# A change to a kernel

A Trainium2 kernel in Tile for eight cores. Each change is traced through the code before it is run; then its result is given, and at the end why.

## The inputs

From the reference program:

~~~python
D_MODEL = 1024
BATCH = 1
SEQ = 1024
DEPTH = 2
N_A_LAYERS = DEPTH // 2
N_B_LAYERS = DEPTH - N_A_LAYERS
CHUNK = 128
A_WIDTH = 2 * D_MODEL
A_GROUPS = 8
A_GROUP_CH = A_WIDTH // A_GROUPS
HEAD_DIM = 64
N_Q_HEADS = D_MODEL // HEAD_DIM
N_KV_HEADS = 4
Q_PER_KV = N_Q_HEADS // N_KV_HEADS
B_WIDTH = N_Q_HEADS * HEAD_DIM
KV_WIDTH = N_KV_HEADS * HEAD_DIM
WINDOW = 128
BLOCK = 128
EPS = 1e-6
kernel_name = "yoco_gmlp_swa_sink_hybrid"
_drawn_inputs = setup_float32
def setup_float32(seed: int = 0) -> dict:
    key = jax.random.key(0)
    ks = jax.random.split(key, 20)
    f32 = jnp.float32
    nrm = lambda k, shape, scale: jax.random.normal(k, shape, f32) * scale
    x = jax.random.normal(ks[0], (BATCH, SEQ, D_MODEL), f32)
    a_w_in = nrm(ks[1], (N_A_LAYERS, D_MODEL, 3 * A_WIDTH), D_MODEL ** -0.5)
    a_ln_g = 1.0 + nrm(ks[2], (N_A_LAYERS, A_WIDTH), 0.05)
    a_ln_b = nrm(ks[3], (N_A_LAYERS, A_WIDTH), 0.02)
    a_w_s = nrm(ks[4], (N_A_LAYERS, A_GROUPS, CHUNK, CHUNK), CHUNK ** -0.5)
    a_b_s = 1.0 + nrm(ks[5], (N_A_LAYERS, A_GROUPS, CHUNK), 0.1)
    a_w_out = nrm(ks[6], (N_A_LAYERS, A_WIDTH, D_MODEL), A_WIDTH ** -0.5)
    a_pre_g = 1.0 + nrm(ks[7], (N_A_LAYERS, D_MODEL), 0.05)
    a_post_g = 1.0 + nrm(ks[8], (N_A_LAYERS, D_MODEL), 0.05)
    kv_norm_g = 1.0 + nrm(ks[9], (D_MODEL,), 0.05)
    w_k = nrm(ks[10], (D_MODEL, KV_WIDTH), D_MODEL ** -0.5)
    w_v = nrm(ks[11], (D_MODEL, KV_WIDTH), D_MODEL ** -0.5)
    b_w_in = nrm(ks[12], (N_B_LAYERS, D_MODEL, 2 * B_WIDTH), D_MODEL ** -0.5)
    b_sinks = nrm(ks[13], (N_B_LAYERS, N_Q_HEADS), 0.5)
    b_w_out = nrm(ks[14], (N_B_LAYERS, B_WIDTH, D_MODEL), B_WIDTH ** -0.5)
    b_pre_g = 1.0 + nrm(ks[15], (N_B_LAYERS, D_MODEL), 0.05)
    b_post_g = 1.0 + nrm(ks[16], (N_B_LAYERS, D_MODEL), 0.05)
    return {"x": x, "a_w_in": a_w_in, "a_ln_g": a_ln_g, "a_ln_b": a_ln_b, "a_w_s": a_w_s,
            "a_b_s": a_b_s, "a_w_out": a_w_out, "a_pre_g": a_pre_g, "a_post_g": a_post_g,
            "kv_norm_g": kv_norm_g, "w_k": w_k, "w_v": w_v, "b_w_in": b_w_in, "b_sinks": b_sinks,
            "b_w_out": b_w_out, "b_pre_g": b_pre_g, "b_post_g": b_post_g}
def setup_float32(seed=0):
    import zlib
    import numpy as np
    out = dict(_drawn_inputs(seed))
    spreads = {}
    factors = {'a_ln_b': 5.672}
    for name, (base, spread) in spreads.items():
        noise = np.random.default_rng([zlib.crc32(name.encode()), seed]).standard_normal(out[name].shape)
        drawn = base * np.exp(spread * noise) if base else spread * noise
        out[name] = __import__('jax').numpy.asarray(drawn.astype(out[name].dtype))
    for name, factor in factors.items():
        out[name] = (out[name] * factor).astype(out[name].dtype)
    return out
def setup_inputs():
    return {k: jnp.asarray(v).astype(jnp.bfloat16) for k, v in setup_float32(0).items()}
~~~

## The kernel

This version passes the check below. Parts that the changes do not touch are left out, as marked.

~~~python
from contextlib import ExitStack
import numpy as np
import ml_dtypes
import concourse.bass as bass
from concourse import mybir
from concourse.libnrt import (
    PhysicalAddress,
    get_dma_mask_from_physical,
    logical_to_physical_core_id,
)
AF = mybir.ActivationFunctionType
ALU = mybir.AluOpType
AX = mybir.AxisListType
BF = mybir.dt.bfloat16
F32 = mybir.dt.float32
I16 = mybir.dt.int16
PE = mybir.EngineType.PE
POOL = mybir.EngineType.Pool
DVE = mybir.EngineType.DVE
ACT = mybir.EngineType.Activation
P = 128
D = 1024
KT = 8
EPS = 1e-6
DEPTH = 4
NH = 16
SLOPES = [2.0 ** (-8.0 * (h + 1) / NH) for h in range(NH)]
BIG = 1.0e30
FIN = ((0, 256), (256, 768))
GROUPS = (((1, 2), (4, 5, 6), (3,), (7,)), ((1,), (2,), (4,), (5, 6), (3,), (7,)))
def input_shard_spec():
    return {"x": (None, ("core_a", "core_b"), None)}
# ... lines 33 to 35 left out
    ident = (t == c).astype(np.float32)
# ... lines 37 to 40 left out
    first = np.where(c <= t, t - c, BIG).astype(np.float32)
# ... lines 42 to 49 left out
def kernel(tc, ins, outs):
# ... lines 51 to 64 left out
    ):
        pb_cm = tc.psum_pool(name="pb", bufs=4)
        pb = pb_cm.__enter__()
        base = sp.tile([P, 3 * P], BF, name="base")
        x_pair = sp.tile([P, 2, D], BF, name="x_pair")
        nc.sync.dma_start(out=x_pair[:, 0, :], in_=x_d[0, 0:P, :])
        nc.scalar.dma_start(out=base[:], in_=base_d[:, :])
        gr = sp.tile([40, P], BF, name="gr")
# ... lines 73 to 83 left out
        st_peer = sp.tile([P, 4], F32, name="st_peer")
        y_recv = sp.tile([P, D], BF, name="y_recv")
        k_prev = sp.tile([P, 256], BF, name="k_prev")
        v_prev = sp.tile([P, 256], BF, name="v_prev")
        gath = [
            [
                sp.tile([P, len(g), FIN[c][1]], BF, name=f"gath{c}{g[0]}")
# ... lines 91 to 102 left out
        ) as cc:
# ... lines 104 to 148 left out
            def n_eng(a, b):
                return 16 if (a // 4) == (b // 4) else 8
            big = []
            def ld(out, in_):
                inst = nc.sync.dma_start(out=out, in_=in_)
                ins_ = inst.ins
                if len(big) >= DEPTH:
                    tc.add_manual_dep(
# ... lines 157 to 164 left out
            wv = wp.tile([P, KT, D], BF, tag="w0", name="wv")
            wu = wp.tile([P, KT, D], BF, tag="w1", name="wu")
            wz = wp.tile([P, KT, D], BF, tag="w2", name="wz")
            w_in_k = w_in_d[0].rearrange("(k p) n -> p k n", p=P)
            def ld_v(k):
                nc.sync.dma_start(
                    out=wv[:, k, :],
                    in_=w_in_k[:, k, bass.ds(half * D + 2 * D, D)],
                )
# ... lines 174 to 186 left out
            ws = sp.tile([P, 4, P], BF, name="ws")
            bs = sp.tile([P, 4, P], BF, name="bs")
            rows = sp.tile([P, 4], F32, name="rows")
# ... lines 190 to 200 left out
            def ld_u(f):
                ld(
                    wu[:, :, bass.ts(f, 256)],
                    w_in_k[:, :, bass.ds(half * D + f * 256, 256)],
                )
            def ld_z(f):
                ld(
                    wz[:, :, bass.ts(f, 256)],
                    w_in_k[:, :, bass.ds(half * D + 4 * D + f * 256, 256)],
                )
# ... lines 211 to 220 left out
            wo = wp.tile([P, KT, D], BF, name="wo")
# ... lines 222 to 224 left out
            gpa = sp.tile([P, D], BF, name="gpa")
            gpb = sp.tile([P, D], BF, name="gpb")
            ld(gpa[:], ins["a_post_g"][0].partition_broadcast(P))
            ld(gpb[:], ins["b_post_g"][0].partition_broadcast(P))
            wkv = wp.tile([P, KT, 512], BF, name="wkv")
# ... lines 230 to 235 left out
            dist = sp.tile([P, P], BF, name="dist")
            sink = sp.tile([P, NH], BF, name="sink")
# ... lines 238 to 242 left out
            wq = wp.tile([P, KT, D], BF, tag="w0", name="wq")
            wzb = wp.tile([P, KT, D], BF, tag="w1", name="wzb")
            b_in_k = ins["b_w_in"][0].rearrange("(k p) n -> p k n", p=P)
            def ld_b(w, o, c, load):
                for q in range(4):
                    ks = slice(2 * q, 2 * q + 2)
                    load(w[:, ks, bass.ts(c, 512)], b_in_k[:, ks, bass.ds(o + c * 512, 512)])
            ld_b(wq, 0, 0, ld)
            ld_b(wq, 0, 1, ld)
            ld_b(wzb, D, 0, ld)
            wob = wp.tile([P, KT, D], BF, tag="w2", name="wob")
            wob_k = ins["b_w_out"][0].rearrange("(k p) n -> p k n", p=P)
            def ld_late(after):
                def load(out, in_):
                    tc.add_manual_dep(
                        nc.sync.dma_start(out=out, in_=in_).ins,
                        after.name,
                        mybir.DependencyInfo(
                            mybir.DependencyClass.Sync, mybir.DependencyReason.DATA
                        ),
                        reason="leave the queues to the exchange",
                    )
                ld_b(wzb, D, 1, load)
                for k in range(KT):
                    load(wob[:, k, :], wob_k[:, k, :])
            ident = base[:, 0:P]
            triu = base[:, P : 2 * P]
            prevm = base[:, 2 * P : 3 * P]
            neghalf = sp.tile([P, 2], F32, name="neghalf")
            nc.vector.memset(neghalf[:], -0.5)
            ones_b = sp.tile([P, P], BF, name="ones_b")
            nc.gpsimd.memset(ones_b[:], 1.0)
            order = tc.manual_schedule(engines={PE, DVE, ACT, POOL})
            order.__enter__()
            tiny = sp.tile([P, 4], F32, name="tiny")
            warm = sp.tile([P, 512], BF, name="warm")
# ... lines 279 to 281 left out
            def keep_warm(ps, n, cols=512):
                for _ in range(n):
                    nc.tensor.matmul(
                        ps,
                        warm[:, 0:P],
                        warm[:, 0:cols],
                        start=True,
                        stop=True,
                        skip_group_check=True,
                    )
            wm = pb.tile([P, 512], F32, tag="b", name="wm")
            keep_warm(wm[:], 6)
            gains = sp.tile([P, 40], F32, name="gains")
            gps = pb.tile([P, 32], BF, tag="b", name="gps")
            nc.tensor.transpose(gps[:, 0:8], gr[0:8, :], ident[0:8, 0:8])
            nc.vector.tensor_copy(gains[:, 0:8], gps[:, 0:8])
            ssx = sp.tile([P, 2], F32, name="ssx")
            rstd_x = sp.tile([P, 2], F32, name="rstd_x")
            msx = sp.tile([P, 2], F32, name="msx")
            xTg = sp.tile([P, KT, 2, P], BF, tag="xs", name="xTg")
            v_sb = [sp.tile([P, D], BF, name=f"v_sb{i}") for i in range(2)]
            vps = [
                [pa.tile([P, 512], F32, tag="ac"[i], name=f"vps{i}{c}") for c in range(2)]
                for i in range(2)
            ]
            def x_prep(i, xt):
                sq = rp.tile([P, D], BF, tag="sq", name="sq")
                nc.scalar.activation(sq[:], xt, AF.Square, accum_out=ssx[:, i : i + 1])
                for q in range(2):
                    xps = pb.tile([P, 4, P], BF, tag="b", name="xps")
                    for k in range(4):
                        nc.tensor.transpose(xps[:, k, :], xt[:, bass.ts(q * 4 + k, P)], ident)
                    nc.vector.tensor_tensor(
                        xTg[:, q * 4 : q * 4 + 4, i, :],
                        xps[:],
                        gains[:, q * 4 : q * 4 + 4].unsqueeze(2).to_broadcast([P, 4, P]),
                        ALU.mult,
                    )
            def v_mm(k, i, c):
                nc.tensor.matmul(
                    vps[i][c][:],
                    xTg[:, k, i, :],
                    wv[:, k, bass.ts(c, 512)],
                    start=(k == 0),
                    stop=(k == KT - 1),
                )
            def v_k(k, i):
                for c in range(2):
                    v_mm(k, i, c)
            x_prep(0, x_pair[:, 0, :])
            x_prep(1, x_pair[:, 1, :])
            v_k(0, 0)
            nc.vector.tensor_scalar(msx[:], ssx[:], 1.0 / D, EPS, ALU.mult, ALU.add)
            nc.gpsimd.tensor_tensor(rstd_x[:], msx[:], neghalf[:], ALU.pow)
            ssxe = sp.tile([P, 1], F32, name="ssxe")
            nc.vector.tensor_copy(ssxe[:], msx[:, bass.ds(half_v, 1)])
            v_k(1, 0)
            v_k(0, 1)
# ... lines 340 to 344 left out
            rbc = pb.tile([P, 2, P], F32, tag="b", name="rbc")
            r_hi = sp.tile([P, 2], BF, name="r_hi")
            nc.vector.tensor_copy(r_hi[:], rstd_x[:])
            r_hf = sp.tile([P, 4], F32, name="r_hf")
            nc.vector.tensor_copy(r_hf[:, 0:2], r_hi[:])
            nc.vector.tensor_tensor(r_hf[:, 2:4], rstd_x[:], r_hf[:, 0:2], ALU.subtract)
            dgx = sp.tile([P, 2, 2, P], BF, name="dgx")
            for u in range(2):
                for i in range(2):
                    nc.vector.tensor_scalar_mul(
                        dgx[:, u, i, :], ident, r_hf[:, 2 * u + i : 2 * u + i + 1]
                    )
            for u in range(2):
                nc.tensor.matmul(
                    rbc[:].rearrange("p i t -> p (i t)"),
                    ones_b[:],
                    dgx[:, u].rearrange("p i t -> p (i t)"),
                    start=(u == 0),
                    stop=(u == 1),
                )
            hT = sp.tile([P, KT, 2, P], BF, tag="hh", name="hT")
            for i, slot in ((0, half_v), (1, other_v)):
                for q in range(2):
                    ks = slice(4 * q, 4 * q + 4)
                    nc.vector.tensor_tensor(
                        hT[:, ks, bass.ds(slot, 1), :].rearrange("p k o t -> p k (o t)"),
                        xTg[:, ks, i, :],
                        rbc[:, i, :].unsqueeze(1).to_broadcast([P, 4, P]),
                        ALU.mult,
                    )
            v_k(4, 0)
            v_k(4, 1)
            gps2 = pb.tile([P, 40], BF, tag="b", name="gps2")
            nc.tensor.transpose(gps2[:, 0:40], gr[0:40, :], ident[0:40, 0:40])
            nc.vector.tensor_copy(gains[:, 8:40], gps2[:, 8:40])
            bhalf = sp.tile([P, 8], F32, name="bhalf")
            nc.gpsimd.tensor_scalar_mul(bhalf[:], gains[:, 32:40], 0.5)
            ghalf = sp.tile([P, 8], F32, name="ghalf")
            nc.gpsimd.tensor_scalar_mul(ghalf[:], gains[:, 8:16], 0.5)
            v_k(5, 0)
            v_k(5, 1)
            wcT = sp.tile([P, 4, P], BF, name="wcT")
            wps = pb.tile([P, 4, P], BF, tag="b", name="wps")
            for g in range(4):
                nc.tensor.transpose(wps[:, g, :], ws[:, g, :], ident)
            nc.vector.tensor_tensor(
                wcT[:], wps[:], triu.unsqueeze(1).to_broadcast([P, 4, P]), ALU.mult
            )
            stats = sp.tile([P, 2, 2, 6], F32, name="stats")
            st_send = sp.tile([P, 4], F32, name="st_send")
# ... lines 395 to 398 left out
            for i in range(2):
                for c in range(2):
                    nc.scalar.activation(
                        v_sb[i][:, bass.ts(c, 512)],
                        vps[i][c][:],
                        AF.Gelu_apprx_tanh,
                        scale=rstd_x[:, i : i + 1],
                    )
                    nc.vector.bn_stats(stats[:, i, c, :], v_sb[i][:, bass.ts(c, 512)])
                sti = stats[:, i, :, :].rearrange("p c s -> p (c s)")
                nc.vector.bn_aggr(st_send[:, 2 * i : 2 * i + 2], sti)
# ... lines 410 to 414 left out
            x_own = sp.tile([P, D], BF, name="x_own")
            nc.vector.tensor_copy(
                x_own[:], x_pair[:, bass.ds(half_v, 1), :].rearrange("p o d -> p (o d)")
            )
            uzs = {}
            def uz_mm(w, f2, name):
                ps = pb.tile([P, 2, 256], F32, tag="b", name=name)
                for j in range(2):
                    f = 2 * f2 + j
                    for k in range(KT):
                        nc.tensor.matmul(
                            ps[:, j, :],
                            w[:, k, bass.ts(f, P)],
                            hT[:, k, :, :].rearrange("p i t -> p (i t)"),
                            start=(k == 0),
# ... lines 430 to 432 left out
            def u_part(f2):
                ups = uz_mm(wu, f2, "ups")
                u_sb = rp.tile([P, 2, 256], BF, tag="u_sb", bufs=4, name="u_sb")
                nc.scalar.activation(u_sb[:], ups[:], AF.Gelu_apprx_tanh)
                uzs[f2] = [u_sb]
            def z_part(f2):
                zps = uz_mm(wz, f2, "zps")
                t_sb = rp.tile([P, 2, 256], BF, tag="t_sb", name="t_sb")
                nc.scalar.activation(t_sb[:], zps[:], AF.Tanh, scale=0.5)
                a_sb = rp.tile([P, 2, 256], BF, tag="a_sb", bufs=4, name="a_sb")
                nc.vector.scalar_tensor_tensor(
                    a_sb[:], t_sb[:], 1.0, zps[:], ALU.add, ALU.mult
                )
                uzs[f2].append(a_sb)
            rps = pb.tile([P, 4, P], F32, tag="b", name="rps")
            nc.tensor.matmul(
                rps[:].rearrange("p g t -> p (g t)"),
                ones_b[:],
                wcT[:].rearrange("p g t -> p (g t)"),
                start=True,
                stop=True,
            )
            bsh = sp.tile([P, 4, P], F32, name="bsh")
            nc.gpsimd.tensor_scalar_mul(bsh[:], bs[:], 0.5)
            u_part(0)
            corr = sp.tile([P, KT, P], F32, tag="cf", name="corr")
            for f in range(KT):
                nc.vector.scalar_tensor_tensor(
# ... lines 461 to 463 left out
                    bsh[:, f // 2, :],
                    ALU.mult,
                    ALU.add,
                )
            z_part(0)
            st_m = sp.tile([P, 2], F32, name="st_m")
            st_d = sp.tile([P, 2], F32, name="st_d")
            st_v = sp.tile([P, 2], F32, name="st_v")
            ln_r = sp.tile([P, 2], F32, name="ln_r")
            ln_b = sp.tile([P, 2], F32, name="ln_b")
            nc.vector.tensor_tensor(st_d[:], st_send[:, 0:4:2], st_peer[:, 0:4:2], ALU.subtract)
            nc.vector.tensor_tensor(st_v[:], st_send[:, 1:4:2], st_peer[:, 1:4:2], ALU.add)
            nc.vector.tensor_tensor(st_d[:], st_d[:], st_d[:], ALU.mult)
            nc.vector.tensor_tensor(st_m[:], st_send[:, 0:4:2], st_peer[:, 0:4:2], ALU.add)
            nc.vector.scalar_tensor_tensor(
                st_v[:], st_d[:], 0.5, st_v[:], ALU.mult, ALU.add
            )
            nc.vector.tensor_scalar(st_v[:], st_v[:], 0.5, EPS, ALU.mult, ALU.add)
            nc.gpsimd.tensor_tensor(ln_r[:], st_v[:], neghalf[:], ALU.pow)
            u_part(1)
            nc.vector.scalar_tensor_tensor(
                ln_b[:], st_m[:], -0.5, ln_r[:], ALU.mult, ALU.mult
            )
            vh = sp.tile([P, 2, D], BF, tag="hv", name="vh")
            for i, slot in ((0, half_v), (1, other_v)):
                nc.vector.tensor_scalar(
# ... lines 490 to 492 left out
                    ln_b[:, i : i + 1],
                    ALU.mult,
                    ALU.add,
                )
            s_sb = sp.tile([P, KT, 2, P], BF, tag="xs", name="s_sb")
            def spatial(q):
                sps = pa.tile([P, 2, 2, P], F32, tag="a", name="sps")
                for j in range(2):
                    f = 2 * q + j
                    for i in range(2):
                        nc.tensor.matmul(
                            sps[:, j, i, :],
                            vh[:, i, bass.ts(f, P)],
                            wcT[:, q, :],
                            start=True,
                            stop=True,
                        )
                for j in range(2):
                    f = 2 * q + j
                    nc.vector.scalar_tensor_tensor(
# ... lines 513 to 515 left out
                        corr[:, f, :].unsqueeze(1).to_broadcast([P, 2, P]),
                        ALU.mult,
                        ALU.add,
                    )
            y_t = [sp.tile([P, KT, P], BF, name=f"y_t{i}") for i in range(2)]
            def us_part(f2):
                us = rp.tile([P, 2, 256], BF, tag="us", name="us")
                nc.vector.tensor_tensor(
                    us[:],
                    uzs[f2][0][:],
                    s_sb[:, 2 * f2 : 2 * f2 + 2, :, :].rearrange("p j i t -> p j (i t)"),
                    ALU.mult,
                )
                uzs[f2].append(us)
            def y_part(f2, i):
                u_sb, a_sb, us = uzs[f2]
                nc.vector.tensor_tensor(
                    y_t[i][:, 2 * f2 : 2 * f2 + 2, :],
                    us[:, :, bass.ts(i, P)],
                    a_sb[:, :, bass.ts(i, P)],
                    ALU.mult,
                )
            def yprod(f2):
                us_part(f2)
                y_part(f2, 1)
# ... lines 541 to 559 left out
            distw = sp.tile([P, KT, P], BF, name="distw")
            for p in range(KT):
                nc.gpsimd.tensor_scalar_mul(distw[:, p, :], dist[:], 2.0**-p)
            nc.scalar.activation(tiny[:, 0:1], tiny[:, 1:2], AF.Sqrt)
            gpa32 = sp.tile([P, D], BF, name="gpa32")
            nc.vector.tensor_scalar_mul(gpa32[:], gpa[:], 32.0)
            gpb32 = sp.tile([P, D], BF, name="gpb32")
            nc.vector.tensor_scalar_mul(gpb32[:], gpb[:], 32.0)
            nsink = sp.tile([P, NH], F32, name="nsink")
            nc.vector.tensor_scalar_mul(nsink[:], sink[:], -1.0)
            lg = sp.tile([P, NH, P + 2], F32, name="lg")
            nc.vector.tensor_copy(lg[:, :, P], nsink[:])
            ppy = [pa.tile([P, 512], F32, tag="c", name=f"ppy{c}") for c in range(2)]
            cols = [(0, 512), (512, 512)]
            zcols = [(256 * c, 256) for c in range(4)]
            ssy = sp.tile([P, 8], F32, name="ssy")
            yg = sp.tile([P, D], BF, name="yg")
            y_out = sp.tile([P, D], BF, name="y_out")
            hps = [pb.tile([P, 4, P], F32, tag="b", name=f"hps{q}") for q in range(2)]
            def y_mm(ps, i, c0, n, fs, last):
                for f in fs:
                    nc.tensor.matmul(
                        ps[:, 0:n],
                        y_t[i][:, f, :],
                        wo[:, f, bass.ds(c0, n)],
                        start=(f == 0),
                        stop=(f == last),
                    )
            y_mm(ppy[0], 1, 0, 512, range(0, 6), 7)
            y_mm(ppy[1], 1, 512, 512, range(0, 6), 7)
            y_mm(ppy[0], 1, 0, 512, range(6, 8), 7)
            y_mm(ppy[1], 1, 512, 512, range(6, 8), 7)
            nc.scalar.copy(y_out[:, 0:512], ppy[0][:])
            nc.vector.tensor_copy(y_out[:, 512:1024], ppy[1][:])
            send(1, lambda r: [(r ^ 1, y_recv[:], y_out[:])], lambda r: [(1, 16, y_recv[:])])
            yps = [
                pa.tile([P, 512], F32, tag="a", name="yps0"),
                pa.tile([P, 512], F32, tag="a", name="yps1"),
                pa.tile([P, 512], F32, tag="c", name="yps2"),
                pa.tile([P, 512], F32, tag="c", name="yps3"),
            ]
            ycols = [(0, 256), (256, 256), (512, 384), (896, 128)]
            yap = [yps[i][:, 0:n] for i, (c0, n) in enumerate(ycols)]
            def ss_part(ps, acc):
                n = ps.shape[1]
                sqy = rp.tile([P, 512], BF, tag="sq", name="sqy")
                nc.scalar.activation(sqy[:, 0:n], ps, AF.Square, accum_out=acc)
            def root(a, bias, name, scale=1.0):
                r = sp.tile([P, 2], F32, name=name)
                nc.scalar.activation(r[:, 1:2], a, AF.Sqrt, bias=bias, scale=scale)
                return r
            def inverse(r):
                nc.vector.reciprocal(r[:, 0:1], r[:, 1:2])
            def g_part(dst, ps, g, c0):
                n = ps.shape[1]
                nc.vector.tensor_tensor(
                    dst[:, bass.ds(c0, n)], ps, g[:, bass.ds(c0, n)], ALU.mult
                )
            yy = sp.tile([P, 4], F32, name="yy")
            xy = sp.tile([P, 4], F32, name="xy")
            def yy_part(i):
                c0, n = cols[i]
                junk = rp.tile([P, 512], BF, tag="sq", name="junk")
                nc.scalar.activation(
                    junk[:, 0:n],
                    yg[:, bass.ds(c0, n)],
                    AF.Square,
                    scale=1.0 / 32.0,
                    accum_out=yy[:, i : i + 1],
                )
            def xy_reduce(i, n_acc):
                c0, n = cols[i]
                xyp = rp.tile([P, 512], BF, tag="sqx", bufs=3, name="xyp")
                nc.vector.tensor_tensor_reduce(
                    xyp[:, 0:n],
                    x_own[:, bass.ds(c0, n)],
                    yg[:, bass.ds(c0, n)],
                    2.0 / D,
                    xy[:, n_acc - 1 : n_acc] if n_acc else 0.0,
                    ALU.mult,
                    ALU.add,
                    xy[:, n_acc : n_acc + 1],
                )
            def y_add(i):
                c0, n = ycols[i]
                nc.tensor.matmul(
                    yap[i], ident, y_recv[:, bass.ds(c0, n)], start=False, stop=True
                )
            y_mm(yps[0], 0, 0, 256, range(KT), -1)
            y_mm(yps[1], 0, 256, 256, range(KT), -1)
            y_mm(yps[2], 0, 512, 384, range(5), -1)
            y_add(0)
            y_add(1)
            y_mm(yps[2], 0, 512, 384, range(5, KT), -1)
            y_add(2)
            g_part(yg, yap[0], gpa32, 0)
            ss_part(yap[1], ssy[:, 1:2])
            ss_part(yap[0], ssy[:, 0:1])
            g_part(yg, yap[1], gpa32, 256)
            nc.gpsimd.tensor_scalar(
                ssy[:, 4:5], ssy[:, 0:1], ssy[:, 1:2], D * EPS, ALU.add, ALU.add
            )
            xy_reduce(0, 0)
            ss_part(yap[2], ssy[:, 2:3])
            g_part(yg, yap[2], gpa32, 512)
            nc.gpsimd.tensor_tensor(ssy[:, 5:6], ssy[:, 2:3], ssy[:, 4:5], ALU.add)
            y_mm(yps[3], 0, 896, 128, range(KT), -1)
            y_add(3)
            ss_part(yap[3], ssy[:, 3:4])
            ry = root(ssy[:, 3:4], ssy[:, 5:6], "ry")
            yy_part(0)
            g_part(yg, yap[3], gpa32, 896)
            inverse(ry)
            dgy = sp.tile([P, P], BF, name="dgy")
            nc.vector.tensor_scalar_mul(dgy[:], ident, ry[:, 0:1])
            yy_part(1)
            xy_reduce(1, 1)
            for k in range(KT):
                nc.tensor.matmul(
                    hps[k // 4][:, k % 4, :],
                    x_own[:, bass.ts(k, P)],
                    ident,
                    start=(k % 4 == 0),
                    stop=False,
                    skip_group_check=True,
                )
            keep = pb.tile([P, 512], F32, tag="b", name="keep")
            keep_warm(keep[:], 2)
            for q in (1, 0):
                for j in range(4):
                    k = q * 4 + j
                    nc.tensor.matmul(
                        hps[q][:, j, :],
                        yg[:, bass.ts(k, P)],
                        dgy[:],
                        start=False,
                        stop=True,
                        skip_group_check=True,
                    )
            keep_warm(keep[:], 1)
            hkq = sp.tile([P, 2, KT, P], BF, tag="hh", name="hkq")
            hTk = hkq[:, 0]
            hTq = hkq[:, 1]
            def hk_pair(k):
                nc.vector.tensor_tensor(
                    hTk[:, k : k + 2, :],
                    hps[0][:, k : k + 2, :],
                    gains[:, 16 + k : 18 + k].unsqueeze(2).to_broadcast([P, 2, P]),
                    ALU.mult,
                )
            def hq_part(q):
                for j in range(4):
                    k = q * 4 + j
                    nc.scalar.activation(
                        hTq[:, k, :], hps[q][:, j, :], AF.Copy, scale=gains[:, 24 + k : 25 + k]
                    )
            hk_pair(0)
            hk_pair(2)
            for k in range(4, 8):
                nc.scalar.activation(
                    hTk[:, k, :], hps[1][:, k - 4, :], AF.Copy, scale=gains[:, 16 + k : 17 + k]
                )
            ssh = sp.tile([P, 4], F32, name="ssh")
            nc.gpsimd.tensor_tensor(ssh[:, 0:1], yy[:, 0:1], yy[:, 1:2], ALU.add)
            nc.gpsimd.tensor_scalar(
                ssh[:, 1:2], ssh[:, 0:1], ry[:, 0:1], xy[:, 1:2], ALU.mult, ALU.add
            )
            rh32 = root(ssh[:, 1:2], ssxe[:, 0:1], "rh32", ry[:, 0:1])
            hq_part(1)
            nc.vector.tensor_tensor(
                hTq[:, 0:4, :],
                hps[0][:],
                gains[:, 24:28].unsqueeze(2).to_broadcast([P, 4, P]),
                ALU.mult,
            )
            inverse(rh32)
            kps2 = pa.tile([P, 256], F32, tag="a", name="kps2")
            vps2 = pa.tile([P, 256], F32, tag="a", name="vps2")
            def kv_mm(c, ps, ks):
                for k in ks:
                    nc.tensor.matmul(
                        ps[:],
                        hTk[:, k, :],
                        wkv[:, k, bass.ts(c, 256)],
                        start=(k == 4),
                        stop=(k == 7),
                    )
            kv_mm(0, kps2, (4, 5, 0, 1, 6, 2, 3, 7))
            kv_mm(1, vps2, (4, 5, 0, 1))
            k_own = sp.tile([P, 256], BF, name="k_own")
            v_own = sp.tile([P, 256], BF, name="v_own")
            nc.vector.tensor_scalar_mul(k_own[:], kps2[:], rh32[:, 0:1])
            send(
                2,
                lambda r: [((r + 1) % 8, k_prev[:], k_own[:])],
                lambda r: [(2, n_eng(r, (r + 7) % 8), k_prev[:])],
            )
            rh16 = sp.tile([P, 1], F32, name="rh16")
            nc.gpsimd.tensor_scalar_mul(rh16[:], rh32[:, 0:1], 0.5)
            srh = sp.tile([P, 2], F32, name="srh")
            nc.gpsimd.tensor_scalar_mul(srh[:], rows[:, 0:2], rh32[:, 0:1])
            dist_r = sp.tile([P, KT, P], F32, tag="xs", name="dist_r")
            nc.gpsimd.tensor_scalar_mul(dist_r[:, 4:8, :], distw[:, 4:8, :], rh32[:, 1:2])
            h1 = sp.tile([P, D], BF, name="h1")
            def h1_part(c):
                return nc.vector.scalar_tensor_tensor(
                    h1[:, bass.ts(c, 512)],
                    yg[:, bass.ts(c, 512)],
                    ry[:, 0:1],
                    x_own[:, bass.ts(c, 512)],
                    ALU.mult,
                    ALU.add,
                )
            qT = sp.tile([P, KT, P], BF, name="qT")
            def q_mm(b, qps, js):
                for j in js:
                    p = b * 4 + j
                    for k in range(KT):
                        nc.tensor.matmul(
                            qps[:, j, :],
                            wq[:, k, bass.ts(p, P)],
                            hTq[:, k, :],
                            start=(k == 0),
                            stop=(k == KT - 1),
                        )
            def q_out(b, qps, j0, n):
                nc.scalar.activation(
                    qT[:, b * 4 + j0 : b * 4 + j0 + n, :],
                    qps[:, j0 : j0 + n, :],
                    AF.Copy,
                    scale=rows[:, 2:3],
                )
            kT = sp.tile([P, 4, 2, P], BF, name="kT")
            vd = sp.tile([P, 256], BF, name="vd")
            def kt_part(src, u):
                kps = pt.tile([P, 4, P], BF, tag="t", name="kps")
                for j in range(4):
                    for u2 in range(2):
                        nc.tensor.transpose(
                            kps[u2 * 64 : u2 * 64 + 64, j, :], src[:, bass.ts(j, 64)], ident
                        )
                nc.vector.tensor_copy(kT[:, :, u, :], kps[:])
            sz = sp.tile([P, NH, 64], BF, name="sz")
            def z_mm(c, zp, ks):
                for k in ks:
                    nc.tensor.matmul(
                        zp[:],
                        hTq[:, k, :],
                        wzb[:, k, bass.ts(c, 512)],
                        start=(k == 0),
                        stop=(k == KT - 1),
                    )
            tzs = {}
            def z_tanh(c, zp):
                tzs[c] = rp.tile([P, 512], BF, tag="tz", name="tz")
                nc.scalar.activation(tzs[c][:], zp[:], AF.Tanh, scale=rh16[:, 0:1])
            def z_out(c, zp, a=0, b=8):
                nc.vector.scalar_tensor_tensor(
                    sz[:, c * 8 + a : c * 8 + b, :].rearrange("p h d -> p (h d)"),
                    tzs[c][:, 64 * a : 64 * b],
                    1.0,
                    zp[:, 64 * a : 64 * b],
                    ALU.add,
                    ALU.mult,
                )
            negm = sp.tile([P, NH], F32, name="negm")
            den = sp.tile([P, NH], F32, name="den")
            rr = sp.tile([P, NH], F32, name="rr")
            pm_mask = prevm.bitcast(I16).unsqueeze(1).to_broadcast([P, 2, P])
            y2 = sp.tile([P, D], BF, name="y2")
            y2T = sp.tile([P, KT, P], BF, name="y2T")
            pexp = sp.tile([P, NH, P + 2], BF, name="pexp")
            szr = sp.tile([P, NH, 64], BF, name="szr")
            pTs = {}
            pb_cm.__exit__(None, None, None)
            pt = es.enter_context(tc.psum_pool(name="pt", bufs=4))
            def att_qk(j):
                att = [
                    pt.tile([P, 2, 2, P], F32, tag="t", name=f"att{par}") for par in range(2)
                ]
                for i in range(2):
                    for par in range(2):
                        ps = slice(par * 64, par * 64 + 64)
                        nc.tensor.matmul(
                            att[par][:, i, :, :].rearrange("p u t -> p (u t)"),
                            qT[ps, 2 * j + i, :],
                            kT[ps, j, :, :].rearrange("p u t -> p (u t)"),
                            start=True,
                            stop=True,
                            skip_group_check=True,
                        )
                return att
            def att_cp(att):
                for a in att:
                    nc.vector.copy_predicated(a[:, :, 0, :], pm_mask, a[:, :, 1, :])
            def att_min(j, att, n):
                i, par = n // 2, n % 2
                h = 4 * j + n
                nc.vector.tensor_tensor_reduce(
# ... lines 859 to 862 left out
                    nsink[:, h : h + 1],
                    ALU.add,
                    ALU.min,
                    negm[:, h : h + 1],
                )
            def att_exp(h):
                nc.scalar.activation(
                    pexp[:, h, 0 : P + 1],
                    lg[:, h, 0 : P + 1],
                    AF.Exp,
                    bias=negm[:, h : h + 1],
                    scale=-1.0,
                    accum_out=den[:, h : h + 1],
                )
            def att_mins(j, att):
                for n in range(4):
                    att_min(j, att, n)
            def att_exps(h0, n=4):
                for h in range(h0, h0 + n):
                    att_exp(h)
            def att_rr(h0, n=4):
                hb = slice(h0, h0 + n)
                nc.vector.reciprocal(rr[:, hb], den[:, hb])
            def att_sz(h0, n=4):
                hb = slice(h0, h0 + n)
                nc.gpsimd.tensor_tensor(
                    szr[:, hb, :],
                    sz[:, hb, :],
                    rr[:, hb].unsqueeze(2).to_broadcast([P, n, 64]),
                    ALU.mult,
                )
            def att_pt(h0, js=range(4), ptp=None):
                if ptp is None:
                    ptp = pa.tile([P, 4, P], BF, tag="c", name="ptp")
                for i in js:
                    nc.tensor.transpose(ptp[:, i, :], pexp[:, h0 + i, 0:P], ident)
                pTs[h0] = ptp
            def att_pte(h0, copy, n=4):
                pT = rp.tile([P, 4, P], BF, tag="pT", bufs=4, name="pT")
                copy(pT[:, 0:n, :], pTs[h0][:, 0:n, :])
                pTs[h0] = pT
            def att_mask(h0, eng, n=4):
                pTo = rp.tile([P, 4, P], BF, tag="pTo", bufs=4, name="pTo")
                eng.tensor_tensor(
                    pTo[:, 0:n, :],
                    pTs[h0][:, 0:n, :],
                    triu.unsqueeze(1).to_broadcast([P, n, P]),
                    ALU.mult,
                )
                pTs[h0] = (pTs[h0], pTo)
            def att_o(h0, ot=None, parts=(0, 1)):
                pT, pTo = pTs[h0] if 1 in parts else (pTs[h0], None)
                j = h0 // 4
                if ot is None:
                    ot = pa.tile([P, 512], F32, tag="c", name="ot")
                ops = ot[:, 0:256].rearrange("p (h d) -> p h d", h=4)
                if 0 in parts:
                    for i in range(4):
                        nc.tensor.matmul(
                            ops[:, i, :],
                            pT[:, i, :],
                            v_prev[:, bass.ts(j, 64)],
                            start=(i == 0),
                            stop=False,
                            skip_group_check=True,
                        )
                if 1 in parts:
                    for i in range(4):
                        nc.tensor.matmul(
                            ops[:, i, :],
                            pTo[:, i, :],
                            vd[:, j * 64 : j * 64 + 64],
                            start=False,
                            stop=True,
                            skip_group_check=True,
                        )
                    pTs[h0] = ot
                return ot
            def att_y(h0, n=4):
                nc.vector.scalar_tensor_tensor(
                    y2[:, 64 * h0 : 64 * (h0 + n)],
                    pTs[h0][:, 0 : 64 * n],
                    rh16[:, 0:1],
                    szr[:, h0 : h0 + n, :].rearrange("p h d -> p (h d)"),
                    ALU.mult,
                    ALU.mult,
                )
            def att_yT(h0, n=4):
                k0, m = h0 // 2, n // 2
                tps = pTs[h0][:, 256:384].bitcast(BF).rearrange("p (i t) -> p i t", i=2)
                for i in range(m):
                    nc.tensor.transpose(tps[:, i, :], y2[:, bass.ts(k0 + i, P)], ident)
                pTs[h0] = tps
            def att_yTe(h0, n=4, copy=nc.scalar.copy):
                k0, m = h0 // 2, n // 2
                copy(y2T[:, k0 : k0 + m, :], pTs[h0][:, 0:m, :])
            def out_mm(h0, n=4, cs=(0, 1, 2), ks=None):
                for c in cs:
                    c0, w = zcols[c]
                    for k in ks or range(h0 // 2, (h0 + n) // 2):
                        nc.tensor.matmul(
                            zout[c],
                            y2T[:, k, :],
                            wob[:, k, bass.ds(c0, w)],
                            start=(k == 0),
                            stop=(k == KT - 1),
                        )
            qps0 = pa.tile([P, 4, P], F32, tag="c", name="qps")
# ... lines 971 to 973 left out
            nc.scalar.activation(tiny[:, 0:1], tiny[:, 1:2], AF.Exp)
            nc.scalar.activation(dist_r[:, 0:2, :], distw[:, 0:2, :], AF.Copy, scale=rh32[:, 1:2])
            kt_part(k_own, 0)
            kt_part(k_prev, 1)
            kv_mm(1, vps2, (6, 2, 3, 7))
            nc.vector.tensor_scalar_mul(v_own[:], vps2[:], rh32[:, 0:1])
            send(
                3,
# ... lines 982 to 985 left out
            nc.scalar.activation(
                dist_r[:, 2:4, :], distw[:, 2:4, :], AF.Copy, scale=rh32[:, 1:2]
            )
            q_mm(0, qps0, (2,))
            att_cp(att0)
            nc.gpsimd.tensor_tensor(vd[:], v_own[:], v_prev[:], ALU.subtract)
            q_mm(0, qps0, (3,))
            q_out(0, qps0, 2, 2)
            qps1 = pa.tile([P, 4, P], F32, tag="c", name="qps")
            q_mm(1, qps1, (0,))
            att_mins(0, att0)
            zp0 = pa.tile([P, 512], F32, tag="a", name="zp")
# ... lines 998 to 1010 left out
            att_pte(0, nc.scalar.copy)
            att_mask(0, nc.gpsimd)
            att_exps(5, 3)
            q_out(1, qps1, 2, 2)
# ... lines 1015 to 1024 left out
            zp1 = pa.tile([P, 512], F32, tag="a", name="zp")
            z_mm(1, zp1, range(0, 4))
            att_rr(4)
            att_pte(4, nc.vector.tensor_copy)
            att_mask(4, nc.gpsimd)
            att_cp(att3)
            att_min(3, att3, 0)
# ... lines 1032 to 1040 left out
            att_o(4, pt.tile([P, 512], F32, tag="t", name="ot"))
            z_mm(1, zp1, range(4, 8))
            att_pte(8, nc.scalar.copy)
            att_mask(8, nc.gpsimd)
            att_exps(13, 2)
            zout = [
                pa.tile([P, 512], F32, tag="a", name="zout0")[:, 0:256],
                pt.tile([P, 512], F32, tag="t", name="zout1")[:, 0:256],
                pt.tile([P, 512], F32, tag="t", name="zout2")[:, 0:256],
# ... lines 1050 to 1053 left out
            pt3 = pt.tile([P, 4, P], BF, tag="t", name="ptp")
# ... lines 1055 to 1067 left out
            zout.append(pa.tile([P, 512], F32, tag="a", name="zout3")[:, 0:256])
# ... lines 1069 to 1089 left out
            sso = sp.tile([P, 8], F32, name="sso")
            og = sp.tile([P, D], BF, name="og")
            for c in range(4):
                ss_part(zout[c], sso[:, c : c + 1])
                if c < 3:
                    g_part(og, zout[c], gpb32, 256 * c)
            nc.gpsimd.tensor_scalar(
                sso[:, 4:5], sso[:, 0:1], sso[:, 1:2], D * EPS, ALU.add, ALU.add
            )
            nc.gpsimd.tensor_tensor(sso[:, 5:6], sso[:, 2:3], sso[:, 4:5], ALU.add)
            ro = root(sso[:, 3:4], sso[:, 5:6], "ro")
            g_part(og, zout[3], gpb32, 768)
            inverse(ro)
            fin = [sp.tile([P, FIN[c][1]], BF, name=f"fin{c}") for c in range(2)]
            sc = sp.tile([P, 1024], BF, name="sc")
            def scale_part(c0, n):
                nc.vector.tensor_scalar_mul(
                    sc[:, bass.ds(c0, n)], og[:, bass.ds(c0, n)], ro[:, 0:1]
                )
            def fin_one(c, c0, n):
                nc.vector.scalar_tensor_tensor(
                    fin[c][:, bass.ds(c0 - FIN[c][0], n)],
                    og[:, bass.ds(c0, n)],
                    ro[:, 0:1],
                    h1[:, bass.ds(c0, n)],
                    ALU.mult,
                    ALU.add,
                )
            def fin_part(c, c0, n):
                nc.vector.tensor_tensor(
                    fin[c][:, bass.ds(c0 - FIN[c][0], n)],
                    sc[:, bass.ds(c0, n)],
                    h1[:, bass.ds(c0, n)],
                    ALU.add,
                )
            def store(q, c, r0, n, src, off=0, wid=None):
                c0, w = FIN[c]
                c0, w = c0 + off, wid or w
                o = out_d[0, r0 * P : (r0 + n) * P, bass.ds(c0, w)].rearrange(
                    "(r p) w -> p r w", p=P
                )
                if q == 0:
                    nc.sync.dma_start(out=o, in_=src, cond=(1 - notzero))
                else:
                    nc.scalar.dma_start(out=o, in_=src, cond=(1 - notzero_a))
            nc.scalar.activation(sc[:, 768:1024], og[:, 768:1024], AF.Copy, scale=ro[:, 0:1])
            fin_one(0, 0, 256)
            final_gather(fin[0], 0)
# ... lines 1138 to 1150 left out
~~~

## The check

Each version is built for the chip and then run in the instruction-level simulator with its race detector on. The run must end, and the outputs must be finite and agree with the reference within bounds. A version can fail by a data race, a semaphore race, a deadlock, NaN or inf, wrong values, a read of memory that it has not written, or a refusal by the build. The simulator fills memory that was never written with NaN and refuses most reads of bytes that still belong to an earlier tile. Tile gives a tile its slot at its first write; tiles of one tag take their slots in the order in which the code first writes them, while other ready work may be reordered; a deadlock over slots is found when the kernel is built.

## Change 1, to the kernel above

~~~diff
--- before.py
+++ after.py
@@ -627,6 +627,17 @@
                     scale=1.0 / 32.0,
                     accum_out=yy[:, i : i + 1],
                 )
+            def yy_pool():
+                junk = rp.tile([P, 512], BF, tag="sqp", bufs=1, name="junkp")
+                nc.gpsimd.scalar_tensor_tensor(
+                    junk[:],
+                    yg[:, 0:512],
+                    1.0 / D,
+                    yg[:, 0:512],
+                    ALU.mult,
+                    ALU.mult,
+                    accum_out=yy[:, 0:1],
+                )
             def xy_reduce(i, n_acc):
                 c0, n = cols[i]
                 xyp = rp.tile([P, 512], BF, tag="sqx", bufs=3, name="xyp")
@@ -667,35 +678,29 @@
             y_add(3)
             ss_part(yap[3], ssy[:, 3:4])
             ry = root(ssy[:, 3:4], ssy[:, 5:6], "ry")
-            yy_part(0)
             g_part(yg, yap[3], gpa32, 896)
-            inverse(ry)
-            dgy = sp.tile([P, P], BF, name="dgy")
-            nc.vector.tensor_scalar_mul(dgy[:], ident, ry[:, 0:1])
+            dgx = sp.tile([P, P], BF, name="dgx")
+            nc.vector.tensor_scalar_mul(dgx[:], ident, ry[:, 1:2])
+            yy_pool()
             yy_part(1)
             xy_reduce(1, 1)
-            for k in range(KT):
+            def h_mm(k, lhs, rhs, first):
                 nc.tensor.matmul(
                     hps[k // 4][:, k % 4, :],
-                    x_own[:, bass.ts(k, P)],
-                    ident,
-                    start=(k % 4 == 0),
-                    stop=False,
+                    lhs[:, bass.ts(k, P)],
+                    rhs,
+                    start=(first and k % 4 == 0),
+                    stop=not first,
                     skip_group_check=True,
                 )
+            for k in range(4):
+                h_mm(k, yg, ident, True)
             keep = pb.tile([P, 512], F32, tag="b", name="keep")
             keep_warm(keep[:], 2)
-            for q in (1, 0):
-                for j in range(4):
-                    k = q * 4 + j
-                    nc.tensor.matmul(
-                        hps[q][:, j, :],
-                        yg[:, bass.ts(k, P)],
-                        dgy[:],
-                        start=False,
-                        stop=True,
-                        skip_group_check=True,
-                    )
+            for k in range(4, 8):
+                h_mm(k, yg, ident, True)
+            for k in (4, 5, 6, 7, 0, 1, 2, 3):
+                h_mm(k, x_own, dgx[:], False)
             keep_warm(keep[:], 1)
             hkq = sp.tile([P, 2, KT, P], BF, tag="hh", name="hkq")
             hTk = hkq[:, 0]
@@ -720,11 +725,11 @@
                     hTk[:, k, :], hps[1][:, k - 4, :], AF.Copy, scale=gains[:, 16 + k : 17 + k]
                 )
             ssh = sp.tile([P, 4], F32, name="ssh")
+            nc.gpsimd.tensor_scalar(
+                ssh[:, 1:2], ssxe[:, 0:1], ry[:, 1:2], xy[:, 1:2], ALU.mult, ALU.add
+            )
             nc.gpsimd.tensor_tensor(ssh[:, 0:1], yy[:, 0:1], yy[:, 1:2], ALU.add)
-            nc.gpsimd.tensor_scalar(
-                ssh[:, 1:2], ssh[:, 0:1], ry[:, 0:1], xy[:, 1:2], ALU.mult, ALU.add
-            )
-            rh32 = root(ssh[:, 1:2], ssxe[:, 0:1], "rh32", ry[:, 0:1])
+            rh32 = root(ssh[:, 1:2], ssh[:, 0:1], "rh32", ry[:, 1:2])
             hq_part(1)
             nc.vector.tensor_tensor(
                 hTq[:, 0:4, :],
@@ -733,6 +738,7 @@
                 ALU.mult,
             )
             inverse(rh32)
+            inverse(ry)
             kps2 = pa.tile([P, 256], F32, tag="a", name="kps2")
             vps2 = pa.tile([P, 256], F32, tag="a", name="vps2")
             def kv_mm(c, ps, ks):
~~~

### Trace

1. Hunks in order.
 - Hunk 1 adds `yy_pool`: a Pool `scalar_tensor_tensor`, `junk` in `rp` tag `sqp` (bufs=1, 512 x 2 = 1024 B), reading `yg[:, 0:512]`, writing `yy[:, 0:1]`.
 - Hunk 2 drops `yy_part(0)`, the early `inverse(ry)` and `dgy`. It adds a second `dgx` [P,P] in `sp` from `ry[:, 1:2]`, and calls `yy_pool()`. `h_mm` first puts `yg` through `ident`, then `x_own` through `dgx`. `keep` now comes between the first writes of `hps[0]` and `hps[1]`.
 - Hunk 3: `ssh[:, 1:2]` becomes `ssxe * ry1 + xy1`, and `rh32` takes bias `ssh[:, 0:1]` and scale `ry[:, 1:2]`.
 - Hunk 4: `inverse(ry)` follows `inverse(rh32)`.

2. Algebra of h. Write r = `ry[:, 1:2]` = sqrt(sum y^2 + D*EPS). `yg` is 32*y*g, so the old bank held x + yg/r = h. The new bank holds yg + r*x = r*h. Both copies `hTk` and `hTq` therefore carry a factor r.

3. Does the norm carry the same factor? `msx` is mean x^2 + EPS, and `ssxe` is its own-half column. `xy[:, 1:2]` is (2/D)*sum x*yg, chained over two reduces. `yy` sums to sum yg^2/1024. New `ssh1` = r*ssxe + xy. The root is sqrt(r*ssh1 + yy) = sqrt(r^2*ssxe + r*xy + yy) = r*rms(h), with EPS scaled by r^2 as well. The reciprocal is 1/(r*rms), and r*h times it is h/rms. This closes for `k_own` and `v_own`.

4. Consumers of `rh32`. `rh16` is 0.5*`rh32[:, 0:1]`; `z_tanh` and `att_y` apply it to sums over `hTq`, so r cancels in each. `szr` takes raw `zp` (factor r), and `att_y` multiplies it by `rh16`: cancels. For the logits, raw q has factor r, k is normalised, `srh` has 1/(r*rms), and `dist_r` has `rh32[:, 1:2]` = r*rms. The product of `dist_r` and `srh` is free of r. The body of `att_min` is partly left out; what is printed has both terms carrying the same factor.

5. Could the masked distance overflow? `BIG` is 1e30; `dist_r` is F32. Even with r*rms near 1e3 the product is 1e33, below 3.4e38. The later factor is at most of order one. It stays finite.

6. Precision. `dgx` rounds r to bf16, about 2^-9 relative, on the x part. Before, `dgy` rounded 1/r equally on the y part. h1 does not use it: `h1_part` reads `ry[:, 0:1]` in F32. The error is of ordinary bf16 size, so no wrong value follows.

7. PSUM bits in `hps[0]`. k=0 has start=True: the bank's bits are cleared and columns 0..127 are written. k=1 (start=False) finds clear bits and overwrites columns 128..255; k=2 and 3 likewise. In `hps[1]` k=4 has start=True, 5..7 overwrite. The second loop runs 4,5,6,7,0,1,2,3 with start=False: all bits are set, so each adds. The PSUM page of the Trainium skill allows just this idiom of `first_mm` only on the first matmul of the bank with disjoint columns. `keep_warm` with start=True hits the bank of `keep`, a different slot. Matmul order is program order on the PE. It closes.

8. Orientation: lhsT = `yg[:, ts(k,P)]` [token, channel], rhs `ident` [token, token], result [channel, token]. With `dgx[:]`, column t is scaled by r of token t. Correct; both operands are bf16 in SBUF.

9. Slots of `pb` tag `b`, four of them. First writes are now `hps0`, `keep`, `hps1`. The live set is three tiles, one below the four. Earlier tiles (`ups`, `zps`, `rps`) have their readers ahead in the order and none waits on `hps`. No cycle appears. `pb_cm.__exit__` still comes after the last use.

10. Name clash: `dgx` was already `sp.tile([P, 2, 2, P], BF, name="dgx")`. Does anything read the old one later? Its only readers are the two `rbc` matmuls, run inline well before; no closure mentions `dgx`. If the tag is shared, the new 256 B tile sits in a 1024 B slot, and the DVE write waits for those PE reads, long done. If it is not shared, the tile costs 256 B as `dgy` did. `sp` shares tags elsewhere by this pattern (`xTg`, `s_sb`, `dist_r` on `xs`). It closes.

11. Engine order. DVE: `g_part(yg, yap[3])`, `dgx` (waits for the ACT root), `xy_reduce(1, 1)`, then `hk_pair`s (wait for PE). PE: `h_mm` 0..3 need `yg[:, 0:512]`, which two `g_part`s write; 4..7 need columns 512..1023 from `yap[2]` and `yap[3]`; the x pass needs `dgx`. ACT: root, `yy_part(1)`, copies, root of `rh32`. Pool: `yy_pool` needs only `yg`; `ssh1` needs `xy`; `ssh0` needs ACT's `yy1` and its own `yy0`. All arrows point backwards: no deadlock.

12. Pool to Pool: `yy0` is written and read by Pool, and the `ssh` columns are written by Pool. The GPSIMD page warns only about partitions served by another core; here each partition stays with its core, and Tile supplies the semaphores anyway. `ssh[:, 0:1]` and `ssh[:, 1:2]` are disjoint and both written before the root reads them.

13. Moved `inverse(ry)`: who reads `ry[:, 0:1]`? `dgy` and the old `ssh1` are gone. The remaining printed reader is `h1_part`, defined after the new `inverse(ry)`, so every call follows it. No unwritten read.

14. Legality of the Pool instruction. Operands are SBUF, bf16 in and out, immediate 1.0/D, accumulator `yy[:, 0:1]` F32, so it is not a low-precision sum. The value is sum(yg*yg/1024), equal to the old Square with scale 1/32. May Pool's `scalar_tensor_tensor` give an accumulator output? The Trainium skill does not say; it describes accumulator outputs for VectorE and ScalarE. The other printed Pool calls have none. This stays the open point, for H.

15. Space: `junkp` adds 1024 B, and `dgy` goes (256 B). The total cannot be formed from the printed lines; growth is under 1 KiB.

16. Weighing: algebra, bits, slots and order all close. The riskiest new access is the x pass adding onto `yg` in `hps`, closed by `start=(first and k % 4 == 0)`. The remaining risk is refusal of the Pool accumulator output. The forecast is a pass, with H second.

Verdict before the run: it passes the check (chance of passing: 69 in 100).

### Result

The version was refused by the build.

~~~text
ValueError: I-1715: Engine Pool is invalid for TensorScalarPtr instruction. Must be DVE. A scalar_tensor_tensor runs only on the Vector engine (DVE), and the compiler refuses the program. Use nc.vector.scalar_tensor_tensor
~~~

## Trying a fix

The message refuses the instruction itself: `scalar_tensor_tensor` becomes a TensorScalarPtr instruction, which may run only on DVE, and the engine asked for is Pool. The change brought it in with `nc.gpsimd.scalar_tensor_tensor` in `yy_pool`. Step 14 of the trace doubted only the `accum_out`; the call would be refused without it too. No other printed line issues this call on Pool. The repair has to put sum(yg*yg)/1024 over columns 0 to 511 into `yy[:, 0:1]`, still off ACT, since the change took `yy_part(0)` from there. `nc.vector.tensor_tensor_reduce`, in the form that `xy_reduce(0, 0)` already uses, multiplies two tensors, scales by a number and sums from 0.0, so scale 1.0 / D gives that value. It needs no new form of instruction, and the call keeps its place.

~~~diff
--- before.py
+++ after.py
@@ -630,12 +630,13 @@
             def yy_pool():
                 junk = rp.tile([P, 512], BF, tag="sqp", bufs=1, name="junkp")
-                nc.gpsimd.scalar_tensor_tensor(
+                nc.vector.tensor_tensor_reduce(
                     junk[:],
                     yg[:, 0:512],
+                    yg[:, 0:512],
                     1.0 / D,
-                    yg[:, 0:512],
-                    ALU.mult,
-                    ALU.mult,
-                    accum_out=yy[:, 0:1],
+                    0.0,
+                    ALU.mult,
+                    ALU.add,
+                    yy[:, 0:1],
                 )
             def xy_reduce(i, n_acc):
~~~

No printed Pool call of the refused kind remains. The DVE reads `yg` columns that it wrote itself and fills `yy[:, 0:1]` before Pool adds the two sums, so no wait turns backwards. Both inputs start at partition 0. What the refusal may have hidden is the reused name `dgx`, the 1024 B of `junkp`, or the factor r meeting a left-out line. The algebra closes over the printed lines, so a pass is likely. Chance of passing: 82 in 100.

The patched version passed the check.

The run confirms that moving the sum to DVE ends the refusal, and that the other lines of the change pass; the patched version was not run on a chip. The patch cures the fault. Pool's add of the two sums now needs the DVE's sum, but the Pool instruction before it already waits for `xy_reduce(1, 1)`, which comes later on the DVE. The patch gives up the Pool placement: the sum now stands in the DVE order behind the new `dgx`, which waits for the root on ACT, and the name `yy_pool` no longer fits. No other printed line needs mending.

## Why change 1 failed

The rule comes from the message: a `scalar_tensor_tensor` runs only on the Vector engine. The engine alone decides, so the operands, the accumulator output and the slot play no part. Before the change every printed call of this instruction, such as those that write `corr`, `ln_b` and `a_sb`, stood on `nc.vector`, and this sum was an ACT `AF.Square` in `yy_part(0)`.

On a chip. The build refuses this version, so no program exists and nothing reaches a chip.

The trace in hindsight. Step 14 reached the right instruction and asked the wrong question: "May Pool's `scalar_tensor_tensor` give an accumulator output?" It took for granted that the instruction itself exists on Pool, and step 16 then left only the accumulator output as a risk behind a pass. In the printed kernel Pool gets `tensor_tensor`, `tensor_scalar`, `tensor_scalar_mul` and `memset`. Even the product and sum into `ssh` was written as a Pool `tensor_scalar` with pointer scalars. That contrast does not prove the rule, but it marks the call as a new instruction for that engine.

Step 15's growth under 1 KiB holds only if the new `dgx` shares the old slot. If it does not, its 256 B replace those of `dgy` and the growth is the full 1024 B; the outcome does not turn on this. The algebra of steps 2 to 4, the bank reasoning of step 7 and the slots of step 9 agree with the patched version, which keeps those lines and passes.

To carry over. When a change moves work to GpSimd, check first that the opcode is allowed on that engine at all, before its accumulator or dtypes; `scalar_tensor_tensor` is refused anywhere but the Vector engine.
